# A change to a kernel

A Trainium2 kernel in raw Bass. Each change is traced through the code before it is run; then its result is given, and at the end why.

## The inputs

From the reference program:

~~~python
D_MODEL = 1024
BATCH = 1
SEQ = 128
DEPTH = 2
DEC_BATCH = 1
DEC_SEQ = 512
PAST_LEN = 128
GRID_W = 64
MIX_W = D_MODEL
N_HEADS = 4
QK_DIM = 64
V_DIM = 2 * QK_DIM
ATTN_W = N_HEADS * V_DIM
F_GROUPS = 4
F_CH = (MIX_W - ATTN_W) // F_GROUPS
FOURIER_W = F_GROUPS * F_CH
QK_W = N_HEADS * 2 * QK_DIM
IN_W = 2 * QK_W + ATTN_W + FOURIER_W
ROPE_THETA = 10000.0
Q_BLOCK = 128
D_FF = 2816
N_EXPERTS = 8
TOP_K = 2
D_FF_E = 1024
N_DENSE = (DEPTH + 1) // 2
N_MOE = DEPTH // 2
N_MOD = 6
EPS = 1e-6
kernel_name = "hybrid_diffattn_fnet_prefix_dit_step"
_drawn_inputs = setup_inputs
def setup_inputs(seed: int = 0) -> dict:
    key = jax.random.key(seed)
    ks = jax.random.split(key, 24)
    D = D_MODEL
    def nrm(k, shape, s):
        return jax.random.normal(k, shape, jnp.float32) * s
    return {
        "x_prompt": nrm(ks[0], (BATCH, SEQ, D), 1.0),
        "x_sample": nrm(ks[1], (DEC_BATCH, DEC_SEQ, D), 1.0),
        "cache_k": nrm(ks[2], (DEC_BATCH, DEPTH, PAST_LEN, N_HEADS, 2, QK_DIM), 1.0),
        "cache_v": nrm(ks[3], (DEC_BATCH, DEPTH, PAST_LEN, N_HEADS, V_DIM), 1.0),
        "c": nrm(ks[4], (DEC_BATCH, D), 1.0),
        "c_ctx": nrm(ks[5], (D,), 1.0),
        "g_attn_pre": 1.0 + nrm(ks[6], (DEPTH, D), 0.05),
        "g_attn_post": 1.0 + nrm(ks[7], (DEPTH, D), 0.05),
        "g_ffn_pre": 1.0 + nrm(ks[8], (DEPTH, D), 0.05),
        "g_ffn_post": 1.0 + nrm(ks[9], (DEPTH, D), 0.05),
        "w_ada": nrm(ks[10], (DEPTH, D, N_MOD * D), 0.5 * D ** -0.5),
        "b_ada": nrm(ks[11], (DEPTH, N_MOD * D), 0.01),
        "w_in": nrm(ks[12], (DEPTH, D, IN_W), D ** -0.5),
        "lam_params": nrm(ks[13], (DEPTH, 4, QK_DIM), 0.1),
        "g_subln": 1.0 + nrm(ks[14], (DEPTH, V_DIM), 0.05),
        "w_fnet": nrm(ks[15], (DEPTH, F_GROUPS, F_CH, F_CH), F_CH ** -0.5),
        "w_out": nrm(ks[16], (DEPTH, MIX_W, D), MIX_W ** -0.5),
        "w_gate": nrm(ks[17], (N_DENSE, D, D_FF), D ** -0.5),
        "w_up": nrm(ks[18], (N_DENSE, D, D_FF), D ** -0.5),
        "w_down": nrm(ks[19], (N_DENSE, D_FF, D), D_FF ** -0.5),
        "w_router": nrm(ks[20], (N_MOE, D, N_EXPERTS), D ** -0.5),
        "e_gate": nrm(ks[21], (N_MOE, N_EXPERTS, D, D_FF_E), D ** -0.5),
        "e_up": nrm(ks[22], (N_MOE, N_EXPERTS, D, D_FF_E), D ** -0.5),
        "e_down": nrm(ks[23], (N_MOE, N_EXPERTS, D_FF_E, D), D_FF_E ** -0.5),
    }
def setup_inputs(seed=0):
    import zlib
    import numpy as np
    out = dict(_drawn_inputs(seed))
    spreads = {}
    factors = {}
    for name, (base, spread) in spreads.items():
        noise = np.random.default_rng([zlib.crc32(name.encode()), seed]).standard_normal(out[name].shape)
        drawn = base * np.exp(spread * noise) if base else spread * noise
        out[name] = __import__('jax').numpy.asarray(drawn.astype(out[name].dtype))
    for name, factor in factors.items():
        out[name] = (out[name] * factor).astype(out[name].dtype)
    return out
~~~

## The kernel

This version passes the check below. Parts that the changes do not touch are left out, as marked.

~~~python
import itertools
import math
from contextlib import ExitStack
import numpy as np
import concourse.bass as bass
from concourse import mybir
from concourse.alu_op_type import AluOpType as ALU
F32 = mybir.dt.float32
F32R = mybir.dt.float32r
U32 = mybir.dt.uint32
I32 = mybir.dt.int32
ACT = mybir.ActivationFunctionType
# ... lines 13 to 18 left out
NT = T // 128
H, QK, V = 4, 64, 128
# ... lines 21 to 23 left out
RING = 3
FIRST = 8
COLS = UNIT // KC
N_BLK = F_DENSE // COLS
EXP_BLK = F_EXP // COLS
SLOTS = 256
ROUNDS = -(-T // SLOTS)
COLS_T = 2 * (ROUNDS * E + 2)
EXP_UNITS = [("gate", 0), ("up", 0), ("gate", 1), ("up", 1), ("down", 0), ("gate", 2), ("up", 2), ("down", 1),
             ("gate", 3), ("up", 3), ("down", 2), ("down", 3)]
N_EU = len(EXP_UNITS)
EPS = 1e-6
FAR = 1048576.0
# ... lines 37 to 51 stand in the diff
        if l == 0:
            units += [("gate", l, 0), ("up", l, 0)]
            for b in range(1, N_BLK):
                units += [("gate", l, b), ("up", l, b), ("down", l, b - 1)]
            units += [("down", l, N_BLK - 1)]
        else:
            units += [(kind, l, e * EXP_BLK + q) for e in range(E) for kind, q in EXP_UNITS]
    return units
def stat_no(l, kind, t=0):
    if kind == "pre_a" and l == 0:
        return t + 1
    base = {"post_a": 5 + 20 * l, "pre_f": 5 + 20 * l, "post_f": 15 + 20 * l, "pre_a": 15}[kind]
# ... lines 64 to 68 left out
def stat_col(l, kind, t=0):
    return l * 40 + {"pre_a": 0, "sub": 20, "post_a": 5, "pre_f": 10, "post_f": 15}[kind] + t
class Fills:
    def __init__(self):
        self.total = [0] * 8
        self.named = {}
        self.i, self.per = None, None
    def enter(self, i, per):
        self.i, self.per, self.at = i, per, list(self.total)
    def leave(self, n):
        for b, k in self.per.items():
            assert self.total[b] - self.at[b] == k, (b, k, self.total[b] - self.at[b])
        assert all(self.total[b] == self.at[b] for b in range(8) if b not in self.per)
        for b, k in self.per.items():
            self.total[b] = self.at[b] + n * k
        self.i = None
    def next(self, key, b):
        before, k = self.total[b], self.per.get(b, 0) if self.i is not None else 0
        self.total[b] += 1
        self.named[key] = (b, before + 1, k)
        return before if not k else before + self.i * k
def build(nc, dram, out):
    units = plan_units()
    unit_no = {u: n for n, u in enumerate(units)}
    N_STATIC = unit_no["gate", 1, 0]
    split_no = list(itertools.accumulate((u[0] != "ada" for u in units), initial=0))
    with ExitStack() as ctx:
# ... lines 96 to 212 left out
        total = sb("total", [128, E])
# ... lines 214 to 239 left out
        bank_free = [sem(f"bank_free{b}") for b in range(8)]
# ... lines 241 to 274 left out
        zero_ready, zero_stored, ident_r_ready = sem("zero_ready"), sem("zero_stored"), sem("ident_r_ready")
        hn_stored, rows_here, added, all_added = sem("hn_stored"), [sem(f"rows_here{h}") for h in range(2)], sem("added"), sem("all_added")
        sum_here = [sem(f"sum_here{t}") for t in range(NT)]
        xh_ready, xl_ready = sem("xh_ready"), sem("xl_ready")
        esg_ready, ehv_ready, ehid_h_ready, ehid_ready = sem("esg_ready"), sem("ehv_ready"), sem("ehid_h_ready"), sem("ehid_ready")
        yrow_ready, pool_mark = sem("yrow_ready"), sem("pool_mark")
        dve_step = sem("dve_step")
        left_ready = sem("left_ready")
        slot_ready = sem("slot_ready")
# ... lines 284 to 289 stand in the diff
        block = ctx.enter_context(nc.Block())
        @block.tensor
        def _(pe):
            mm = nc.tensor.matmul
            def fill(key, b):
                before = fills.next(key, b)
                if not (isinstance(before, int) and before == 0):
                    pe.wait_ge(bank_free[b], before)
            def all_read():
                for b in range(8):
                    if fills.total[b]:
                        pe.wait_ge(bank_free[b], fills.total[b])
# ... lines 302 to 310 left out
            def ada(n, b=7):
                _, l, u = units[n]
                s = n % RING
                pe.wait_ge(raw_landed[s], 16 * (n // RING + 1))
                fill(("ada_row", l, u), b)
                for k in range(KC):
                    j = k % 4
                    last = mm(ps[32 * j:32 * j + 32, b * BANK:b * BANK + COLS], cond[:, k, :], raw[s][:, k * COLS:(k + 1) * COLS],
                              start=(k < 4), stop=(k >= 4))
                last.then_inc(bank_full[b], 1)
            def ada_turn(n, b=7):
                _, l, u = units[n]
                row = fills.named["ada_row", l, u]
                pe.wait_ge(bank_free[row[0]], row[1])
                fill(("ada_col", l, u), b)
                for j in range(2):
# ... lines 327 to 344 stand in the diff
                        turn(c + 2)
                    pe.wait_ge(hn_ready, KC * m + c + 1)
                    product(c)
                pe.wait_ge(bank_free[4], fills.total[4])
                pe.wait_ge(bank_free[6], fills.total[6])
            def first_products(n, keys):
                def product(k):
                    if k == 0:
                        pe.wait_ge(wl_ready, split_no[n] + 1)
# ... lines 354 to 371 left out
            def proj_in(l):
                for u in range(1, 6):
                    n = unit_no["in", l, u]
# ... lines 375 to 382 left out
                all_read()
# ... lines 384 to 388 left out
                for u in range(6, 8):
                    n = unit_no["in", l, u]
# ... lines 391 to 400 left out
                all_read()
            def attention(l):
                n = unit_no["in", l, 7] + 1
# ... lines 404 to 426 left out
                def values(s):
                    h, t = steps[s]
                    tiles = [0, 1, 2, 3, 5] if t < 4 else [4]
                    pe.wait_ge(bank_free[4], fills.named["aT", l, s][1])
                    fill(("o", l, s), 6)
                    for i, kt in enumerate(tiles):
                        last = mm(bank(6, 0, V), aT[:, s % 2, i * 128:(i + 1) * 128], vt[:, kt, h * V:(h + 1) * V],
                                  start=(i == 0), stop=(i == len(tiles) - 1))
                    last.then_inc(bank_full[6], 1)
                turn = None
                for s in range(len(steps)):
                    scores(s)
                    if turn is not None:
                        ada_turn(turn)
# ... lines 441 to 447 stand in the diff
                        n += 1
                    if s:
                        turn_probs(s - 1)
                    if count == 2:
                        ada_turn(turn)
                        ada(n)
                        turn = n
                        n += 1
                if turn is not None:
                    ada_turn(turn)
# ... lines 458 to 460 left out
                assert n == unit_no["dft", l, 0], (l, n, unit_no["dft", l, 0])
                all_read()
# ... lines 463 to 469 left out
            def fourier(l):
# ... lines 471 to 481 left out
                n = unit_no["dft", l, 0]
                pe.wait_ge(wl_ready, split_no[n] + 1)
                for g in range(G):
# ... lines 485 to 495 left out
                    if g == 1:
                        gate_rows(2 * l)
# ... lines 498 to 506 left out
                for h in range(H):
                    b = (6, 0, 2, 4)[h]
                    pe.wait_ge(bank_free[b + 1], fills.total[b + 1])
# ... lines 510 to 513 left out
            def gate_rows(g):
                pe.wait_ge(gcol_ready, g + 1)
                for cond in range(2):
                    for hf in range(2):
                        b = 4 + 2 * cond + hf
                        fill(("gate_bc", g, cond, hf), b)
                        for c in range(4):
                            last = mm(bank(b, c * 128, (c + 1) * 128), gcol[:, 4 * hf + c, cond:cond + 1].broadcast_to([128, 128]),
                                      ident, start=True, stop=True)
                        last.then_inc(bank_full[b], 1)
            def proj_out(l):
                pe.wait_ge(mf_ready, 2 * G * (l + 1))
                for hf in range(2):
                    for kh in range(2):
                        n = unit_no["out", l, 2 * hf + kh]
# ... lines 529 to 531 left out
                        for t in range(NT):
# ... lines 533 to 543 left out
                            elif t == NT - 1:
                                last.then_inc(sums_used, 1)
            def hidden(l, key, n0, i, slots, k):
                for part, name in enumerate(("gate", "up")):
                    if key[0] == "first" and part == 0:
# ... lines 549 to 570 left out
            def dense():
                l, nb = 0, N_BLK
                gate_rows(1)
                n0 = unit_no["gate", l, 0]
                hidden(l, ("first", l), n0, 0, [n0 % RING, (n0 + 1) % RING], 0)
                with pe.Fori(0, nb - 1) as i:
                    fills.enter(i, {0: 2, 2: 2, 4: 3, 5: 3, 6: 2, 7: 2})
                    hidden(l, ("body", l), n0 + 2, i, [(n0 + 2) % RING, n0 % RING], 3)
                    down(l, ("body", l), n0 + 4, i, (n0 + 1) % RING, 3)
                    fills.leave(nb - 1)
                n = unit_no["down", l, nb - 1]
                down(l, ("last", l), n, 0, n % RING, 0)
            def turn_rows(key, to, j, b):
                fill((key, "xg", j), b)
                for c in (2 * j, 2 * j + 1):
                    for st in range(2):
                        last = nc.tensor.transpose(bank(b, (c % 2) * SLOTS + st * 128, (c % 2) * SLOTS + (st + 1) * 128),
                                                   xrow[to][:, st, c * 128:(c + 1) * 128], ident)
                last.then_inc(bank_full[b], 1)
# ... lines 590 to 596 left out
            def experts():
# ... lines 598 to 612 left out
                all_read()
                gate_rows(3)
# ... lines 615 to 622 left out
                for j in range(4):
                    turn_rows("ahead", 0, j, j)
# ... lines 625 to 633 left out
                def turn(p, h, tiles, more=True):
                    for j, (kind, q) in enumerate(EXP_UNITS):
# ... lines 636 to 649 left out
                        else:
# ... lines 651 to 659 left out
                                                      w[:, f * D + hf * 512:f * D + hf * 512 + 512],
                                                      start=(q == 0 and f == 0 and i == 0),
                                                      stop=(q == EXP_BLK - 1 and f == 1 and i == 2), skip_group_check=True)
                                    if q == EXP_BLK - 1:
                                        last.then_inc(bank_full[b], 1)
                            if q < EXP_BLK - 1:
                                last.then_inc(sums_used, 1)
                            elif tiles == 1:
                                for hf in range(2):
                                    fill((named(p), h, "y", 1, hf), 6 + hf)
# ... lines 670 to 683 stand in the diff
                    left = pe.value_load(left_i[0:1, column], min_val=-T, max_val=T)
                    before = list(fills.total)
                    with pe.If(left > 128):
                        turn(p, h, 2, more)
                    with pe.Else():
                        fills.total = list(before)
                        turn(p, h, 1, more)
                pe.wait_ge(left_ready, 1)
                for e in range(E):
                    either(e // 2, e % 2, slice(e, e + 1), e < E - 1)
                pe.wait_ge(trips_ready, 1)
                pairs = pe.value_load(trips_i[0:1, 0:1], min_val=E // 2, max_val=ROUNDS * E // 2)
                with pe.If(pairs > E // 2):
                    pe.wait_ge(rows_here[0], 32 * (E // 2 + 1))
                    for j in range(4):
                        turn_rows("again", 0, j, j)
                    with pe.Fori(E // 2, pairs) as p:
                        fills.enter(p - E // 2, {0: 8, 1: 8, 2: 8, 3: 8, 4: 2, 5: 2, 6: 2, 7: 2})
                        for h in range(2):
                            either(p, h, bass.ds(p * 2 + h, 1))
                        fills.leave(1)
# ... lines 705 to 712 left out
            for u in range(FIRST):
                ada(u, 6 + u % 2)
                if u:
                    ada_turn(u - 1, 5)
            ada_turn(FIRST - 1, 5)
            for l in range(L):
                turn_norm(l, "pre_a", first_products(unit_no["in", l, 0], [("in", l, 0), ("in", l, 1)]))
# ... lines 720 to 724 left out
                first = first_products(unit_no["gate", 0, 0], [(("first", 0), "gate", j) for j in range(2)])
                turn_norm(l, "pre_f", first if l == 0 else router_products)
                (dense, experts)[l]()
        def turned_by(eng, key, p):
            full(eng, key, 0 if isinstance(p, int) else p - E // 2)
        def full(eng, key, i=0, back=0):
            b, first, k = fills.named[key]
            first -= back * k
            eng.wait_ge(bank_full[b], first + i * k if k else first)
        def multiplied(eng, n):
            kind, l, u = units[n]
            nb = N_BLK
            if kind == "out" and u % 2 == 0:
                eng.wait_ge(sums_used, 2 * l + 1 + u // 2)
            elif kind == "ada":
                full(eng, ("ada_row", l, u))
            elif kind == "in":
                full(eng, ("in", l, 2 * u + 1) if u < 6 else ("val", l, u - 6, NT - 1))
            elif kind == "dft":
                full(eng, ("mf", l, G - 1))
            elif kind == "out":
                full(eng, ("mix", l, u // 2, NT - 1))
            elif kind == "down":
                full(eng, (("body", l) if u < nb - 1 else ("last", l), "down", 2 * NT - 1), u)
            else:
                full(eng, (("body", l) if u else ("first", l), kind, 1), u - 1)
        def free(ins, key):
            ins.then_inc(bank_free[fills.named[key][0]], 1)
        @block.sync
        def _(sp):
# ... lines 755 to 760 left out
            def unit(n, i=0, k=0, slot=None):
# ... lines 762 to 764 left out
                elif n >= RING and units[n - RING][0] == "ada":
                    multiplied(sp, n - RING)
                elif n >= RING:
# ... lines 768 to 771 left out
                for j in range(N_EU):
                    m = N_STATIC + j
                    sp.wait_ge(wl_ready, split_no[N_STATIC - RING] + j + 1 + turn * N_EU)
                    sp.dma_start(raw[m % RING][:, :], dram["stream"][bass.ds(m + e * N_EU, 1)].rearrange("a p n -> p (a n)")).then_inc(raw_landed[m % RING], 16)
            n = 0
            while n < FIRST:
                unit(n)
                n += 1
                if 2 <= n < 2 + NT:
# ... lines 781 to 787 stand in the diff
                sp.dma_start(kT[:, :, T_LAT:T], dram["cache_k"][l]).then_inc(cache_landed, 16)
                sp.dma_start(vt[:, NT, :], dram["cache_v"][l]).then_inc(cache_landed, 16)
                if l == 1:
                    sp.wait_ge(x_ready, 2 * NT)
                    sp.dma_start(w_fn[:, :], dram["w_fnet"][1]).then_inc(params_landed, 16)
                ready = unit_no["in", l, 7] + 1
                while n < ready + RING:
                    unit(n)
                    n += 1
# ... lines 797 to 802 left out
                body = unit_no["gate", l, 0] + 2 + RING
                while n < body:
                    unit(n)
                    n += 1
                last = unit_no["down", l, N_BLK - 1]
# ... lines 808 to 812 left out
                while n <= last:
                    unit(n)
                    n += 1
            while n < N_STATIC:
# ... lines 817 to 834 left out
        def _(pool):
# ... lines 836 to 840 left out
            def split(n, i=0, k=0):
                s = n % RING
                if units[min(n, len(units) - 1)][0] == "ada":
# ... lines 844 to 861 left out
            def rsqrt(l, kind, width, no, count=1, eps=EPS):
                c = stat_col(l, kind, no)
                pool.wait_ge(ssq_ready, stat_no(l, kind, no))
                nc.gpsimd.tensor_scalar(msq[:, c:c + count], ssq[:, c:c + count], 1.0 / width, eps, ALU.mult, ALU.add).then_inc(pool_step, 1)
                steps[0] += 1
                pool.wait_ge(pool_step, steps[0])
                nc.gpsimd.tensor_tensor(rstd[:, c:c + count], msq[:, c:c + count], mhalf[:, 0:count], ALU.pow).then_inc(rstd_ready, 1)
# ... lines 869 to 880 left out
            def two_norms(first, second):
                for t in range(NT + 1):
                    if t < NT:
                        if first[1] == "post_a":
                            rsqrt_mixed(first[0], t)
                        else:
                            rsqrt(*first, D, t)
# ... lines 888 to 927 left out
            def upto(n1):
                nonlocal n
                while n < n1:
                    split(n)
                    n += 1
            for l in range(L):
                if l == 0:
                    for t in range(NT):
                        rsqrt(0, "pre_a", D, t)
# ... lines 937 to 940 left out
                upto(unit_no["in", l, 7] + 1)
                sub_norm(l)
                upto(unit_no["dft", l, 0] + 1)
                upto(min(unit_no["gate", l, 0] + 1, N_STATIC))
                half_sums(l)
                two_norms((l, "post_a"), (l, "pre_f"))
                if l == 0:
                    pool.wait_ge(hn_ready, KC + 3)
                    upto(unit_no["gate", l, 0] + 2)
# ... lines 950 to 957 left out
                if l == 0:
                    last = unit_no["down", l, N_BLK - 1]
# ... lines 960 to 987 left out
                if l + 1 < L:
                    two_norms((l, "post_f"), (l + 1, "pre_a"))
                else:
                    for t in range(NT):
                        rsqrt(l, "post_f", D, t)
        @block.scalar
        def _(act):
            def split(n, i=0, k=0):
                s = n % RING
# ... lines 997 to 1004 stand in the diff
                nc.scalar.activation(to[:, t, :], src[:, t, :], ACT.Square, accum_out=ssq[:, c:c + 1]).then_inc(ssq_ready, 1)
            def normalise(l, kind, t):
                act.wait_ge(rstd_ready, stat_no(l, kind, t))
                c = stat_col(l, kind, t)
                nc.scalar.activation(z[:, t, :], x[:, t, :], ACT.Copy, scale=rstd[:, c:c + 1]).then_inc(z_ready, 1)
            def mixed_square(l, hf, t):
                full(act, ("mix", l, hf, t))
                b = (5 * hf + t) % 8
                c = stat_col(l, "post_a", t)
# ... lines 1014 to 1022 left out
            def two_norms(first, second, to):
                r = 2 * first[0] + (first[1] == "post_f")
                for t in range(NT + 2):
                    if t < NT:
                        act.wait_ge(y_ready, t + 1)
                        square(*first, acc, t, to)
# ... lines 1029 to 1033 left out
            def norm_high(l, kind):
                m = 2 * l + (kind == "pre_f")
                sh = SH_A if kind == "pre_a" else SH_F
                act.wait_ge(mul_ready, m + 1)
                for c in range(KC):
                    b = fills.named["turn", m, c][0]
# ... lines 1040 to 1049 left out
            def ahead(stage):
                nonlocal n
                while n < min(stage + RING, N_STATIC):
                    split(n)
                    n += 1
# ... lines 1055 to 1057 left out
            nc.scalar.activation(cond[:, :, 0:2], vc, ACT.Silu).then_inc(cond_act, 1)
            nc.scalar.copy(dft_h[:, :], consts[:, 256:512]).then_inc(act_const, 1)
            nc.scalar.copy(rt_h[:, :, :], w_rt[:, :, :]).then_inc(act_const, 1)
            full(act, ("lam",))
            free(nc.scalar.activation(lame[:, :, :].rearrange("p l a -> p (l a)"), bank(0, 0, 2 * L), ACT.Exp), ("lam",))
            for t in range(NT + 1):
                if t < NT:
                    act.wait_ge(x_here[t], 16)
                    square(0, "pre_a", x, t, junk)
                if t:
# ... lines 1068 to 1077 stand in the diff
                            full(act, ("in", l, c))
                            nc.scalar.activation(qT[:, c, :].rearrange("p (a n) -> p a n", a=2), pair(2 * (c % 4)), ACT.Copy,
                                                 scale=-SCALE).then_inc(q_out, 1)
                            act.wait_ge(q_out, H * l + c + 1)
                            act.nop().then_inc(bank_free[2 * (c % 4)], 1)
                        if c >= 8:
                            full(act, ("in", l, c))
# ... lines 1085 to 1093 stand in the diff
                        full(act, ("o", l, s - 2))
                    w = T if s % NT < 4 else 128
                    free(nc.scalar.copy(aT[:, s % 2, 0:w], bank(4, 0, w)), ("aT", l, s))
                def o_square(s):
                    h, t = divmod(s, NT)
                    c = stat_col(l, "sub") + t * H + h
                    b, count, _ = fills.named["o", l, s]
                    act.wait_ge(bank_free[b], count)
                    if H * NT * l + s:
                        act.wait_ge(osq_ready, H * NT * l + s)
                    nc.scalar.activation(o_junk[:, :], o_all[:, t, h * V:(h + 1) * V], ACT.Square,
                                         accum_out=ssq[:, c:c + 1]).then_inc(osq_ready, 1)
                for s in range(H * NT):
                    h, t = divmod(s, NT)
                    for m in range(2):
                        act.wait_ge(nmax_ready, 40 * l + 2 * s + m + 1)
                        src = pair(2 * m) if t < 4 else bank(2 * m, 0, T_CTX)
                        dst = probs[:, s % 2, m, 0:T].rearrange("p (a n) -> p a n", a=2) if t < 4 else probs[:, s % 2, m, 0:T_CTX]
                        if s >= 2 and m == 0:
                            full(act, ("aT", l, s - 2))
                        free(nc.scalar.activation(dst, src, ACT.Exp, bias=smn[:, m:m + 1], scale=-1.0,
                                                  accum_out=ssum[:, m, t, h:h + 1]), ("score", l, s, m))
                    if s >= 3:
# ... lines 1117 to 1123 stand in the diff
                turned(H * NT - 1)
                o_square(H * NT - 2)
                o_square(H * NT - 1)
                for g2 in range(2):
                    for t in range(NT):
                        full(act, ("z", l, t, g2))
                        nc.scalar.copy(z_h[:, t, 2 * g2:2 * g2 + 2, :], bank(2 + (NT * g2 + t) % 6, 0, 512).rearrange("p (g e) -> p g e", g=2)).then_inc(zh_ready, 1)
                ahead(unit_no["dft", l, 0])
                act.wait_ge(o_ready, H * NT * (l + 1))
                for g in range(G):
# ... lines 1134 to 1140 left out
                for u in range(4):
                    ahead(unit_no["out", l, u])
# ... lines 1143 to 1150 left out
                def silu(key, i):
                    for j in range(2):
                        full(act, (key, "gate", j), i)
# ... lines 1154 to 1158 left out
                n0 = unit_no["gate", l, 0]
                ahead(n0)
                silu(("first", l), 0)
# ... lines 1162 to 1181 left out
                assert n == unit_no["down", l, nb - 1] + 1
                ahead(n - 1)
                multiplied(act, unit_no["up", l, nb - 1])
                two_norms((l, "post_f"), (l + 1, "pre_a"), junk)
# ... lines 1186 to 1192 left out
            for t in range(NT):
                full(act, ("ht", t))
                b = fills.named["ht", t][0]
# ... lines 1196 to 1202 left out
            def rows_high(key, to, j, p=0):
                turned_by(act, (key, "xg", j), p)
                b = fills.named[key, "xg", j][0]
                nc.scalar.copy(xg[to][:, 2 * j:2 * j + 2, 0, :], bank(b, 0, 2 * SLOTS).rearrange("p (c n) -> p c n", c=2)).then_inc(xh_ready, 1)
            for j in range(4):
                rows_high("ahead", 0, j)
            sums = 2 * L
            def two(at):
                return slice(at, at + 2) if isinstance(at, int) else bass.ds(at, 2)
            def turn(p, h, more=True, nxt=True):
                for q in range(EXP_BLK):
                    turned_by(act, (named(p), h, "exp", "gate", q), p)
# ... lines 1215 to 1221 left out
                    if q < EXP_BLK - 1 or more:
                        turned_by(act, (named(p), h, "exp", "up", q), p)
                        exp_split((4, 6, 9, N_EU)[q], p, h)
                    if q:
                        act.wait_ge(sums_used, sums + q + h * (EXP_BLK - 1) + p * (2 * (EXP_BLK - 1)))
                    if 0 < q < EXP_BLK - 1:
                        exp_split((None, 7, 10)[q], p, h)
                    turned_by(act, (named(p), h, "hidden", q), p)
                    nc.scalar.copy(ehid_h[:, :, :].rearrange("p a n -> p (a n)"), bank(2 * (q % 2), 0, 2 * SLOTS)).then_inc(ehid_h_ready, 1)
# ... lines 1231 to 1240 stand in the diff
                    act.wait_ge(tab_landed, 16)
                nc.scalar.copy(gslot[:, :], tab[:, two(p * 4 + 2 * h), 1]).then_inc(gslot_taken, 1)
                turned_by(act, (named(p), h, "y", 0, 1), p)
                turned_by(act, (named(p), h, "y", 1, 1), p)
                if more:
                    exp_split(N_EU + 2, p, h)
                act.wait_ge(gslot_taken, 1 + h + p * 2)
                act.wait_ge(added, ADDED_0 + h * 32 + p * 64)
                for st in range(2):
# ... lines 1250 to 1260 left out
            with act.If(pairs > E // 2):
                for j in range(4):
                    rows_high("again", 0, j)
# ... lines 1264 to 1273 left out
        def _(dve):
# ... lines 1275 to 1280 left out
            def ada_row(l, u):
                full(dve, ("ada_row", l, u))
                b = fills.named["ada_row", l, u][0]
                free(v.tensor_copy(arow[:, :], ps[:, b * BANK:b * BANK + COLS]), ("ada_row", l, u))
            def ada_col(l, u):
                full(dve, ("ada_col", l, u))
                b = fills.named["ada_col", l, u][0]
                free(v.tensor_tensor(modc[:, l, 2 * u:2 * u + 2, :], bank(b, BANK - 4, BANK).rearrange("p (j a) -> p j a", j=2),
                                     vcol[:, l, V_BADA + 2 * u:V_BADA + 2 * u + 2].unsqueeze(2).broadcast_to([128, 2, 2]),
                                     ALU.add), ("ada_col", l, u))
            def ada_done(l, u):
                b, count, _ = fills.named["ada_col", l, u]
                dve.wait_ge(bank_free[b], count)
            def modulation(l, kind):
                m = 2 * l + (kind == "pre_f")
                sc, vg = (SC_A, V_GAPRE) if kind == "pre_a" else (SC_F, V_GFPRE)
# ... lines 1297 to 1303 left out
            def norm_low(l, kind):
                m = 2 * l + (kind == "pre_f")
                sh = SH_A if kind == "pre_a" else SH_F
                dve.wait_ge(mul_ready, m + 1)
                def context(c):
# ... lines 1309 to 1311 left out
                    b = fills.named["turn", m, c][0]
# ... lines 1313 to 1316 left out
                    if c + 1 < KC:
                        context(c + 1)
                    dve.wait_ge(nrm_h_ready, KC * m + c + 1)
                    v.tensor_tensor(hn_l[:, c, :], nrm_v[:, c % 2, :], hn_h[:, c, :].bitcast(F32), ALU.subtract).then_inc(hn_ready, 1)
                    if m == 0 and c == 3:
                        low_unit(FIRST + 1)
            def tail(l, kind, produce):
                for t in range(NT + 1):
                    if t < NT:
# ... lines 1326 to 1334 stand in the diff
                    free(v.tensor_copy(o_all[:, t, h * V:(h + 1) * V], bank(6, 0, V)), ("o", l, s))
                def lowest(s, m):
                    full(dve, ("score", l, s, m))
                    if s % NT < 4:
                        ins = v.tensor_reduce(smn[:, m:m + 1], pair(2 * m), AX.XY, ALU.min)
                    else:
                        ins = v.tensor_reduce(smn[:, m:m + 1], bank(2 * m, 0, T_CTX), AX.X, ALU.min)
                    ins.then_inc(nmax_ready, 1)
                def difference(s):
                    h, t = divmod(s, NT)
                    w = T if t < 4 else T_CTX
                    for m in range(2):
                        b, count, _ = fills.named["score", l, s, m]
                        dve.wait_ge(bank_free[b], count)
# ... lines 1349 to 1352 left out
                for s in range(H * NT):
                    lowest(s, 0)
                    lowest(s, 1)
                    if s == NT - 1:
                        halves = fT[:, :, 0:T_LAT].rearrange("p g (a n) -> p g a n", a=2)
                        v.tensor_tensor(fold[:, :, 0, :], halves[:, :, 0, :], halves[:, :, 1, :], ALU.add).then_inc(fold_ready, 1)
                        v.tensor_tensor(fold[:, :, 1, :], halves[:, :, 0, :], halves[:, :, 1, :], ALU.subtract).then_inc(fold_ready, 1)
                    if col:
                        ada_col(*col)
                        col = None
                    if s:
# ... lines 1364 to 1370 stand in the diff
                        ada_row(*col)
                        done = col
                assert not todo
                if col:
                    ada_col(*col)
                difference(H * NT - 1)
                drain_o(H * NT - 2)
                drain_o(H * NT - 1)
                ada_done(*done)
# ... lines 1380 to 1387 left out
            def fourier(l):
# ... lines 1389 to 1397 left out
                gate_rows(2 * l)
# ... lines 1399 to 1412 left out
                for h in range(H):
                    full(dve, ("sub", l, h))
                    b = fills.named["sub", l, h][0]
# ... lines 1416 to 1428 left out
            def gate_rows(g):
                for cond in range(2):
                    for hf in range(2):
                        full(dve, ("gate_bc", g, cond, hf))
                        v.tensor_copy(gate_bc[:, cond, hf * 512:(hf + 1) * 512], bank(4 + 2 * cond + hf, 0, 512)).then_inc(gate_ready, 1)
                dve.wait_ge(gate_ready, 4 * (g + 1))
                for b in range(4, 8):
                    dve.nop().then_inc(bank_free[b], 1)
# ... lines 1437 to 1446 left out
            def mixed_residual(l):
# ... lines 1448 to 1457 left out
                for t in range(NT + 2):
# ... lines 1459 to 1464 left out
                    if t < NT:
                        for hf in range(2):
                            b, count, _ = fills.named["mix", l, hf, t]
                            dve.wait_ge(bank_free[b], count)
# ... lines 1469 to 1490 left out
            def route():
# ... lines 1492 to 1515 left out
                link(v.tensor_copy(total[:, :], bank(0, NT * E, (NT + 1) * E)))
# ... lines 1517 to 1530 left out
            def counts():
                for r in range(ROUNDS):
                    link(v.tensor_scalar(left_f[:, r * E:(r + 1) * E], total[:, :], -float(r * SLOTS), None, ALU.add))
                v.tensor_copy(left_i[:, :], left_f[:, :]).then_inc(left_ready, 1)
                link(v.tensor_reduce(most[:, 0:1], total[:, :], AX.X, ALU.max))
# ... lines 1536 to 1560 left out
            def rows_low(key, to, j, p=0):
                b = fills.named[key, "xg", j][0]
                at = j + 1 + ({"ahead": 0, "again": 4 * E}[key] if isinstance(key, str) else 4 + 4 * key[1] + p * 8)
                dve.wait_ge(xh_ready, at)
                v.tensor_tensor(xg[to][:, 2 * j:2 * j + 2, 1, :], bank(b, 0, 2 * SLOTS).rearrange("p (c n) -> p c n", c=2),
                                xg[to][:, 2 * j:2 * j + 2, 0, :].bitcast(F32), ALU.subtract).then_inc(xl_ready, 1)
                dve.wait_ge(xl_ready, at)
                dve.nop().then_inc(bank_free[b], 1)
# ... lines 1569 to 1572 left out
            def expert_turn(p, h, more=True, nxt=True):
# ... lines 1574 to 1586 left out
                    dve.wait_ge(ehid_ready, nth)
                    dve.nop().then_inc(bank_free[2 * (q % 2)], 1)
                low(3, p, h)
                product(0)
                low(4, p, h)
                hidden_low(0)
                low(5, p, h)
                product(1)
                low(6, p, h)
# ... lines 1596 to 1602 stand in the diff
                low(10, p, h)
# ... lines 1604 to 1618 stand in the diff
            def experts():
                counts()
# ... lines 1621 to 1630 stand in the diff
                pairs = dve.value_load(trips_i[0:1, 0:1], min_val=E // 2, max_val=ROUNDS * E // 2)
                with dve.If(pairs > E // 2):
                    for j in range(4):
                        rows_low("again", 0, j)
                    with dve.Fori(E // 2, pairs) as p:
                        for j in range(RING):
                            low(j, p, 0)
                        expert_turn(p, 0)
                        expert_turn(p, 1, False)
            dve.wait_ge(params_landed, 80)
# ... lines 1641 to 1651 left out
            for u in range(FIRST):
                ada_row(0, u)
                ada_col(0, u)
            ada_done(0, FIRST - 1)
            modulation(0, "pre_a")
            low_unit(FIRST)
            for l in range(L):
                norm_low(l, "pre_a")
# ... lines 1660 to 1699 left out
                gate_rows(1)
                nb = N_BLK
                dve.wait_ge(sg_ready, 2)
                products(l, ("first", l), 0, 0)
# ... lines 1704 to 1710 left out
                modulation(l + 1, "pre_a")
                def summed(t):
                    rs = (2 * t, 2 * t + 1)
                    add_down(l, ("last", l), 0, 0, rs)
                    for r in rs:
                        dve.wait_ge(bank_free[4 + r % 4], fills.named[(("last", l), "down", r)][1])
# ... lines 1717 to 1750 left out
def kernel(x_prompt, x_sample, cache_k, cache_v, c, c_ctx, g_attn_pre, g_attn_post, g_ffn_pre, g_ffn_post,
# ... lines 1752 to 1763 left out
    units = plan_units()
    stream = np.empty((len(units), 128, UNIT), np.float32)
    for n, (kind, l, u) in enumerate(units):
        e, q = divmod(u, EXP_BLK)
        if kind == "ada":
            stream[n] = wide(w_ada[l], u)
        elif kind == "in":
            stream[n] = wide(w_in[l], in_cols[u])
        elif kind == "dft":
            stream[n] = dft5
        elif kind == "out":
            stream[n] = rows(A(w_out[l])[:, (u // 2) * 512:(u // 2 + 1) * 512], (1 - u % 2) * 512, 512)
        elif kind == "gate":
            stream[n] = wide(w_gate[0], u) if l == 0 else wide(e_gate[0][e], q)
        elif kind == "up":
# ... lines 1779 to 1814 left out
~~~

## The check

Each version is built for the chip and then run in the instruction-level simulator with its race detector on. The run must end, and the outputs must be finite and agree with the reference within bounds. A version can fail by a data race, a semaphore race, a deadlock, NaN or inf, wrong values, a read of memory that it has not written, or a refusal by the build. The simulator fills memory that was never written with NaN and refuses most reads of bytes that still belong to an earlier tile. The race detector takes semaphore waits and drains, with what follows from them, as order. Queue order serves between TensorE's matmuls and transposes, except in the row-tile case below; on another engine it does not order a compute instruction's write after an earlier compute instruction's read, whatever the distance. It also counts as data races, when nothing orders them, two engines on one PSUM bank and 32-partition quadrant, reads included; two matmuls from different row tiles of one tiling mode into one bank and quadrant; and two Pool instructions in which different Q7 cores both read or both write the same 16 partitions, the cores being counted from each operand's start partition. A wait on an engine's compute instruction covers its earlier compute instructions. Most reads of SBUF or PSUM bytes last written under another tensor's name are refused, padding included.

## Change 1, to the kernel above

~~~diff
--- before.py
+++ after.py
@@ -37,15 +37,19 @@
 SCALE = QK ** -0.5
 HALF = T // 2
 BANK = 512
-ADA_STEPS = ((1, 1, 1, 1, 2), (1, 1, 1, 1, 0))
+ADA_STEPS = ((1, 1, 1, 1, 2) * H, (1, 0) * (H * NT // 2))
+GAP = 6
 SH_A, SC_A, GT_A, SH_F, SC_F, GT_F = range(6)
 V_BADA, V_GAPRE, V_GAPOST, V_GFPRE, V_GFPOST, V_C, V_CTX, V_SUB = 0, 48, 56, 64, 72, 80, 88, 96
 def plan_units():
     units = [("ada", 0, u) for u in range(FIRST)]
     ada = [[("ada", 0, u) for u in range(8, 24)] + [("ada", 1, u) for u in range(8)],
-           [("ada", 1, u) for u in range(8, 24)]]
+           [("ada", 1, u) for u in range(8 + GAP, 24)]]
     for l in range(L):
-        units += [("in", l, u) for u in range(8)]
+        units += [("in", l, 0)]
+        if l:
+            units += [("ada", 1, u) for u in range(8, 8 + GAP)]
+        units += [("in", l, u) for u in range(1, 8)]
         units += ada[l]
         units += [("dft", l, 0)]
         units += [("out", l, u) for u in range(4)]
@@ -284,6 +288,8 @@
         ADDED_0 = 16 * (NT + 2)
         def in_time(mx, g):
             return mx[:, 4 + g, 0:T_LAT].rearrange("p (n a) -> p a n", a=2)
+        def first_turn(p, h):
+            return isinstance(p, int) and p + h == 0
         def named(p):
             return p if isinstance(p, int) else "more"
         fills = Fills()
@@ -327,18 +333,36 @@
                     last = mm(bank(b, BANK - 4 + 2 * j, BANK - 2 + 2 * j), arow[:, j * 128:(j + 1) * 128], sel4,
                               start=True, stop=True)
                 last.then_inc(bank_full[b], 1)
+            def gap_units(t):
+                first = unit_no["in", 1, 0] + 1
+                for i in ((0, 1, 2) if t == 0 else (t + 2,)):
+                    if i < GAP:
+                        ada(first + i, 2 * (i % 2))
+                    if i:
+                        ada_turn(first + i - 1, 1)
             def turn_norm(l, kind, product):
-                all_read()
+                gap = (l, kind) == (1, "pre_a")
+                if gap:
+                    gap_units(0)
+                    for b in range(4, 8):
+                        pe.wait_ge(bank_free[b], fills.total[b])
+                else:
+                    all_read()
                 m = 2 * l + (kind == "pre_f")
                 def turn(c):
                     b = 4 + 2 * (c % 2)
                     fill(("turn", m, c), b)
                     for t in range(NT):
                         if c == 0:
+                            if gap and t:
+                                gap_units(t)
                             pe.wait_ge(z_ready, NT * m + t + 1)
                         last = nc.tensor.transpose(bank(b, t * 128, (t + 1) * 128), z[:, t, c * 128:(c + 1) * 128], ident)
                     last.then_inc(bank_full[b], 1)
                 turn(0)
+                if gap:
+                    for b in (1, 3):
+                        pe.wait_ge(bank_free[b], fills.total[b])
                 turn(1)
                 for c in range(KC):
                     if c + 2 < KC:
@@ -441,7 +465,7 @@
                         turn = None
                     if s >= 2:
                         values(s - 2)
-                    count = ADA_STEPS[l][s % NT]
+                    count = ADA_STEPS[l][s]
                     if count:
                         ada(n)
                         turn = n
@@ -670,14 +694,19 @@
                                     pe.nop().then_inc(bank_full[6 + hf], 1)
                         if (kind, q) in (("gate", 1), ("gate", 2), ("gate", 3)):
                             turn_hidden(p, h, q - 1, tiles)
-                        if more and (kind, q) == ("gate", 2):
+                        late = first_turn(p, h)
+                        if more and (kind, q) == ("gate", 3 if late else 2):
                             pe.wait_ge(rows_here[1 - h], 32 + h * 32 + p * 32)
-                            turn_rows((named(p), h), 1 - h, 0, 3)
-                        if more and (kind, q) == ("gate", 3):
+                            turn_rows((named(p), h), 1 - h, 0, 1 if late else 3)
+                        if more and not late and (kind, q) == ("gate", 3):
                             turn_rows((named(p), h), 1 - h, 1, 1)
                         if (kind, q) == ("down", EXP_BLK - 2):
                             turn_hidden(p, h, EXP_BLK - 1, tiles)
-                            if more:
+                            if more and late:
+                                turn_rows((named(p), h), 1 - h, 1, 3)
+                                turn_rows((named(p), h), 1 - h, 2, 1)
+                                turn_rows((named(p), h), 1 - h, 3, 3)
+                            elif more:
                                 turn_rows((named(p), h), 1 - h, 2, 3)
                                 turn_rows((named(p), h), 1 - h, 3, 1)
                 def either(p, h, column, more=True):
@@ -781,7 +810,7 @@
                     sp.dma_start(x[:, n - 2, :], dram["x"][:, n - 2, :]).then_inc(x_here[n - 2], 16)
             for l in range(L):
                 first = unit_no["in", l, 0]
-                while n < first + RING + 1:
+                while n < unit_no["in", l, 4]:
                     unit(n)
                     n += 1
                 multiplied(sp, first)
@@ -997,8 +1026,11 @@
                 if units[n][0] == "ada":
                     return
                 act.wait_ge(raw_landed[s], 16 * (n // RING + 1) + i * (16 * (k // RING)))
-                if not k and n >= RING:
-                    multiplied(act, n - RING)
+                p = n - RING
+                while p >= 0 and units[p][0] == "ada":
+                    p -= RING
+                if not k and p >= 0:
+                    multiplied(act, p)
                 nc.scalar.copy(wh[s][:, :], raw[s][:, :]).then_inc(wh_ready, 1)
             def square(l, kind, src, t, to):
                 c = stat_col(l, kind, t)
@@ -1068,10 +1100,9 @@
                     normalise(0, "pre_a", t - 1)
             ahead(FIRST - 1)
             for l in range(L):
-                n_in = unit_no["in", l, 0]
                 norm_high(l, "pre_a")
                 for u in range(6):
-                    ahead(n_in + u)
+                    ahead(unit_no["in", l, u + 2] + 1 - RING)
                     for j in range(2):
                         c = 2 * u + j
                         if c < 4:
@@ -1085,9 +1116,7 @@
                             nc.scalar.copy(fT[:, c - 8, :].rearrange("p (a n) -> p a n", a=2), pair(2 * (c % 4))).then_inc(f_out, 1)
                             act.wait_ge(f_out, G * l + c - 8 + 1)
                             act.nop().then_inc(bank_free[2 * (c % 4)], 1)
-                for u in range(6, 8):
-                    ahead(n_in + u)
-                nu = n_in + 8
+                nu = unit_no["in", l, 7] + 1
                 def turned(s):
                     full(act, ("aT", l, s))
                     if s >= 2:
@@ -1117,7 +1146,7 @@
                         o_square(s - 3)
                     if s:
                         turned(s - 1)
-                    for _ in range(ADA_STEPS[l][t]):
+                    for _ in range(ADA_STEPS[l][s]):
                         ahead(nu)
                         nu += 1
                 o_square(H * NT - 3)
@@ -1231,10 +1260,12 @@
                     if q < EXP_BLK - 1:
                         turned_by(act, (named(p), h, "exp", "gate", q + 1), p)
                         exp_split((5, 8, 11)[q], p, h)
-                    if q and nxt:
-                        rows_high((named(p), h), 1 - h, q - 1, p)
-                if nxt:
-                    rows_high((named(p), h), 1 - h, 3, p)
+                    late = int(first_turn(p, h))
+                    if q > late and nxt:
+                        rows_high((named(p), h), 1 - h, q - 1 - late, p)
+                for j in range(3 - late, 4):
+                    if nxt:
+                        rows_high((named(p), h), 1 - h, j, p)
                 if more:
                     exp_split(N_EU + 1, p, h)
                 if isinstance(p, int) and p + h == 0:
@@ -1326,9 +1357,16 @@
                         produce(t)
                     if t:
                         residual(l, kind, t - 1)
+                        if t > 1:
+                            ada_col(1, 8 + t - 2)
+                        ada_row(1, 8 + t - 1)
+                for u in range(NT, GAP):
+                    ada_col(1, 8 + u - 1)
+                    ada_row(1, 8 + u)
+                ada_col(1, 8 + GAP - 1)
             def attention(l):
                 col = None
-                todo = [(0, u) for u in range(8, 24)] + [(1, u) for u in range(8)] if l == 0 else [(1, u) for u in range(8, 24)]
+                todo = [(0, u) for u in range(8, 24)] + [(1, u) for u in range(8)] if l == 0 else [(1, u) for u in range(8 + GAP, 24)]
                 def drain_o(s):
                     h, t = divmod(s, NT)
                     full(dve, ("o", l, s))
@@ -1364,7 +1402,7 @@
                         difference(s - 1)
                     if s >= 2:
                         drain_o(s - 2)
-                    for a in range(ADA_STEPS[l][s % NT]):
+                    for a in range(ADA_STEPS[l][s]):
                         if a:
                             ada_col(*col)
                         col = todo.pop(0)
@@ -1596,7 +1634,8 @@
                 low(7, p, h)
                 hidden_low(1)
                 low(8, p, h)
-                if nxt:
+                late = int(first_turn(p, h))
+                if nxt and not late:
                     rows_low((named(p), h), 1 - h, 0, p)
                 product(2)
                 low(9, p, h)
@@ -1604,15 +1643,14 @@
                 hidden_low(2)
                 low(11, p, h)
                 if nxt:
-                    rows_low((named(p), h), 1 - h, 1, p)
+                    rows_low((named(p), h), 1 - h, 1 - late, p)
                 product(3)
                 if more:
                     low(N_EU, p, h)
                 hidden_low(3)
-                if nxt:
-                    rows_low((named(p), h), 1 - h, 2, p)
-                if nxt:
-                    rows_low((named(p), h), 1 - h, 3, p)
+                for j in range(2 - late, 4):
+                    if nxt:
+                        rows_low((named(p), h), 1 - h, j, p)
                 if more:
                     low(N_EU + 1, p, h)
                     low(N_EU + 2, p, h)
@@ -1621,10 +1659,10 @@
                 places()
                 low(0)
                 low(1)
-                gate_rows(3)
                 for j in range(4):
                     rows_low("ahead", 0, j)
                 low(2)
+                gate_rows(3)
                 for e in range(E):
                     expert_turn(e // 2, e % 2, e < E - 1, e < E - 1)
                 dve.wait_ge(trips_ready, 1)
~~~

### Trace

1. The diff, hunk by hunk.
- Constants and `plan_units`: `ADA_STEPS` becomes one entry per step. Units ("ada", 1, 8..13) move between ("in", 1, 0) and ("in", 1, 1).
- `first_turn`: true for the first expert turn only.
- PE `gap_units` and `turn_norm`: six ada units on banks 0, 2 and 1; for layer 1's `pre_a`, `all_read()` becomes partial waits.
- PE attention: `ADA_STEPS[l][s]`.
- PE expert turn: `turn_rows` for the first turn moves later, on banks 1, 3, 1, 3.
- SP: prefetch runs to ("in", l, 4).
- ACT `split`: walks back past ada units. `ahead` is indexed by name. `rows_high` is delayed in the first turn.
- DVE `tail`: `ada_row`/`ada_col` for units 8..13 are put between row tiles; `todo` shrinks.
- DVE expert turn and `experts`: `rows_low` delayed; `gate_rows(3)` later.

2. Counts. `NT` is 5 and `H` is 4. Layer 0: 24 units over 20 steps, against 16 + 8 in `plan_units`. Layer 1: `(1, 0) * 10` is 20 entries and 10 units, and units 14..23 are ten. Step 19 of layer 1 has count 0, so DVE enters the end with `col` None and `todo` empty. The counts agree.

3. Gap units on PE. t=0 runs i=0,1,2: ada(8) bank 0; ada(9) bank 2, turn 8; ada(10) bank 0, turn 9. t=1 gives ada(11) and turn 10, t=2 ada(12) and turn 11, t=3 ada(13) and turn 12, t=4 only turn 13. All six units are filled and turned once. Is `arow` overwritten too early? DVE takes `ada_col(u-1)` before `ada_row(u)`, and that column's full count comes after PE's reading matmuls. Closed.

4. The DVE side, in `tail`. Its printed body is complete: line 1326 is `produce(t)`, then `residual(l, kind, t - 1)`, then the added lines. t=0: `produce(0)`. t=1: `produce(1)`, `residual(0)`, `ada_row(1, 8)`. t=2: `produce(2)`, `residual(1)`, `ada_col(1, 8)`, `ada_row(1, 9)`. t=5 ends with `ada_row(1, 12)`; the loop u=5 takes column 12 and row 13; the last line takes column 13. The sequence matches PE's, unit for unit.

5. Can PE reach ada(8) by the time DVE asks for it at t=1? `ada_row` opens with `full(dve, ("ada_row", l, u))`, a wait on `bank_full[0]` at the count that PE's ada(8) makes. PE issues that in `turn_norm(1, "pre_a", ...)`, which follows `dense()` in program order, whose last call is `down(l, ("last", l), n, 0, n % RING, 0)`.

6. What does that last `down` need? `summed` waits `bank_free[4 + r % 4]` at `fills.named[(("last", l), "down", r)][1]` for `r` in `(2 * t, 2 * t + 1)`, so result r sits in bank 4 + r % 4. The body's `{4: 3, 5: 3, 6: 2, 7: 2}` confirms ten results: r=0,4,8 on bank 4, r=1,5,9 on bank 5. Each `fill` waits for every earlier fill of its bank to be freed. So r=4..7 need r=0..3 freed, and r=8 needs r=4 freed.

7. Who frees r=4? `summed(t)` calls `add_down(l, ("last", l), 0, 0, rs)` with `rs` restricted to 2t and 2t+1, then waits for those frees. r=0,1 go at t=0, r=2,3 at t=1, r=4,5 at t=2. The body of `add_down` and the call that hands `summed` to `tail` are left out; the printed name and argument fit `produce(t)` being `summed(t)`.

8. The two sides joined. DVE at t=1 frees r=2,3, does `residual(0)`, and stops at `ada_row(1, 8)`. PE has issued r=0..7 and stops at r=8, whose fill wants bank 4 freed of r=4. That free lies in `produce(2)`, behind DVE's stop. The Trainium skill's PSUM page says the VectorE queue is strict FIFO and that matmuls start in program order, so neither engine can step past its wait. Could `bank_full[0]` already have the value? Its count is one above all earlier fills of bank 0, and the only printed maker is ada(8)'s `last.then_inc`. A cycle of two engines results.

9. Do the other hunks bring an earlier failure? SP: for l=0, `unit_no["in", 0, 4]` is first + 4, equal to `RING + 1`. ACT: for l=0, `unit_no["in", 0, u + 2] + 1 - RING` is first + u, as before. The walk back past ada units finds the last unit that used `wh[s]`, and its `multiplied` guards the overwrite. Layer-0 schedules stay unchanged.

10. The expert hunks, later in time. In the first turn PE issues j=0 on bank 1 after hidden 2, then j=1,2,3 on banks 3,1,3 after hidden 3. ACT takes j=0 at q=2, j=1 at q=3, then `range(2, 4)`. DVE takes j=0 before `product(3)`, then 1,2,3 after `hidden_low(3)`. PE's j=2 needs j=0 freed, which DVE does earlier. `gate_rows(3)` on DVE follows the ahead rows, while PE fills banks 4-7 first; lines 615 to 622 are left out, and nothing printed there closes a cycle.

11. Weighing. The wait of step 8 is met at the end of layer 0, on every schedule, provided that `produce(t)` is `summed(t)` as printed names indicate. The race questions raised closed. Forecast: DVE waits for ada(8), PE waits for the third fill of bank 4, and the run stops.

Verdict before the run: it deadlocks (chance of passing: 22 in 100).

### Result

The version deadlocked.

~~~text
DeadlockException: Deadlock detected!
simulate(): machine quiescent with 56 timeline(s) still parked — deadlock:
  core 0 I-14761: parked on SemWait { wait: SyncWait { sync_type: semaphore, id: 106, ant_name: Some("bank_full0"), wait_mode: sem_ge_imm, wait_value: Some(55), wait_reg: None }, receive_overhead_ns: 0 }
  core 0 I-15429: parked on SemWait { wait: SyncWait { sync_type: semaphore, id: 131, ant_name: Some("ssq_ready"), wait_mode: sem_ge_imm, wait_value: Some(19), wait_reg: None }, receive_overhead_ns: 35 }
[cut]
~~~

## Trying a fix

Step 8 found this fault: the `bank_full0` line, wait value 55, fits `ada_row(1, 8)` standing before `produce(2)`. The `ssq_ready` line, 19, is likely Pool starving behind it. One repair is to let later tiles free the `down` banks before DVE waits for gap units.

~~~diff
--- before.py
+++ after.py
@@ -1358,8 +1358,9 @@
                     if t:
                         residual(l, kind, t - 1)
-                        if t > 1:
-                            ada_col(1, 8 + t - 2)
-                        ada_row(1, 8 + t - 1)
-                for u in range(NT, GAP):
+                        if t > 3:
+                            ada_col(1, 8 + t - 4)
+                        if t > 2:
+                            ada_row(1, 8 + t - 3)
+                for u in range(NT - 2, GAP):
                     ada_col(1, 8 + u - 1)
                     ada_row(1, 8 + u)
~~~

Row 8 now follows `produce(3)`, so results 8 and 9 can be issued. Column 9, whose turn stands behind `ada(10)` on PE, follows `residual(4)`, in case that unit's load hangs on a Pool split made after the norms. Rows 8 to 13 and their columns still run once, in order. The left-out callers of `tail` and the never-reached expert hunks remain the main risk. Chance of passing: 71 in 100.

The patched version passed the check.

The run confirms that letting later tiles drain first ends the deadlock, in the simulator; the patched version was not run on a chip. It cures the fault but adds more order than the bank counts ask for: by them, row 8 only has to follow `produce(2)`, and it now follows `produce(3)`. The extra tile guards against a Pool split in left-out lines, a guess. Some overlap of gap units with row tiles is given up.

## Why change 1 failed

The deciding rule comes from the code and a skill page: PE and DVE each issue in order, so a wait holds back everything behind it, the frees that the other engine needs included.

Before the change, `tail` held no `ada` work. As far as the printed lines show, DVE's `produce` and `residual` waited for nothing that PE issues after the last `down`, so every bank of that `down` was drained in turn; the body of `residual` is left out.

A chip would hang too: the PSUM page gives VectorE a strict FIFO queue and starts matmuls in program order.

The trace in hindsight. The trace's forecast was right, by the cause the evidence supports. Step 8 decided it, on the bank arithmetic of steps 6 and 7.

Step 7 rested on the body of `add_down` and the call of `tail`, both left out; it said so. The patch only delays the `ada` work within `tail`, and its pass supports that reading. The printed part of the message does not show PE's own wait, so the stop at result 8 is inferred from the bank counts.

Step 9 ends too widely with "Layer-0 schedules stay unchanged". For `("in", 0, 0)`, which is unit 8, the old ACT `split` waited on `multiplied(act, 5)`, an `ada` unit; the new walk back goes below zero and waits for no unit. That is harmless for `wh`, since `ada` units read `raw` and never `wh`. The end of layer 0 also changed on DVE, through `tail`, as step 8 itself uses.

The patched version keeps the expert reordering, the walk back in ACT `split` and the partial waits of `turn_norm`. It passed, so the check found no fault in the parts that steps 3, 9 and 10 had cleared, though no run tested any of those hunks alone.

To carry over. When work fed by a later PE instruction is put into a loop that drains PSUM banks, check that every drain which PE needs before that instruction already precedes the new wait, counting fills per bank against the loop trip that frees each.
